# A change to a kernel

A Trainium2 kernel in Tile. Each change is traced through the code before it is run; then its result is given, and at the end why.

## The inputs

From the reference program:

~~~python
D_MODEL = 1024
BATCH = 1
SEQ = 1024
DEPTH = 1
DEC_BATCH = 8
DEC_SEQ = 8
PAST_LEN = 2048
PAGE_SIZE = 128
N_META = 16
D_FF = 2816
DN_DK = 128
DN_DV = 128
DN_HEADS = D_MODEL // DN_DV
DN_CONV = 4
DN_CHUNK = 64
SWA_HD = 128
SWA_HEADS = D_MODEL // SWA_HD
SWA_KV_HEADS = SWA_HEADS // 4
SWA_GROUP = SWA_HEADS // SWA_KV_HEADS
WINDOW = 128
SWA_BLOCK = 128
RMS_EPS = 1e-6
L2_EPS = 1e-6
DN_QK_W = DN_HEADS * DN_DK
DN_V_W = DN_HEADS * DN_DV
DN_CONV_W = 2 * DN_QK_W + DN_V_W
SWA_Q_W = SWA_HEADS * SWA_HD
SWA_KV_W = SWA_KV_HEADS * SWA_HD
IN_SIZES = (DN_CONV_W, DN_V_W, DN_HEADS, DN_HEADS, SWA_Q_W, SWA_KV_W, SWA_KV_W, D_MODEL, D_MODEL)
D_IN = sum(IN_SIZES)
kernel_name = 'hybrid_gdn_swa_macaron_step'
~~~

The reference program's inputs, by name, type and shape:

~~~text
x_prompt: float32 [1, 1024, 1024]
x_sample: float32 [8, 8, 1024]
state_dn_conv: float32 [1, 8, 3, 3072]
state_dn_ssm: float32 [1, 8, 8, 128, 128]
cache_swa_meta_k: float32 [1, 8, 16, 2, 128]
cache_swa_meta_v: float32 [1, 8, 16, 2, 128]
cache_swa_k: float32 [1, 8, 128, 2, 128]
cache_swa_v: float32 [1, 8, 128, 2, 128]
meta_tokens: float32 [16, 1024]
ffn1_norm_pre: float32 [1, 1024]
ffn1_norm_post: float32 [1, 1024]
ffn1_w_gate: float32 [1, 1024, 2816]
ffn1_w_up: float32 [1, 1024, 2816]
ffn1_w_down: float32 [1, 2816, 1024]
mix_norm_pre: float32 [1, 1024]
mix_norm_post: float32 [1, 1024]
w_in: float32 [1, 1024, 7696]
dn_conv_w: float32 [1, 4, 3072]
dn_a_log: float32 [1, 8]
dn_dt_bias: float32 [1, 8]
dn_norm_w: float32 [1, 128]
swa_sinks: float32 [1, 8]
w_out: float32 [1, 1024, 1024]
ffn2_norm_pre: float32 [1, 1024]
ffn2_norm_post: float32 [1, 1024]
ffn2_w_gate: float32 [1, 1024, 2816]
ffn2_w_up: float32 [1, 1024, 2816]
ffn2_w_down: float32 [1, 2816, 1024]
~~~

## The kernel

This version passes the check below. Parts that the changes do not touch are left out, as marked.

~~~python
import itertools
from contextlib import ExitStack, contextmanager
import numpy as np
import concourse.bass as bass
import concourse.tile as tile
from concourse import mybir
F32 = mybir.dt.float32
F32R = mybir.dt.float32r
BF16 = mybir.dt.bfloat16
AF = mybir.ActivationFunctionType
ALU = mybir.AluOpType
AX = mybir.AxisListType
PSUM = bass.MemoryType.PSUM
DRAM = bass.MemoryType.DRAM
P = 128
D = 1024
KD = D // P
DFF = 2816
NF = DFF // P
NTOK = 1104
EPS = 1e-6
TILES = [(t * 128, 128) for t in range(8)] + [(1024, 80)]
CHUNKS = [(0, 512), (512, 256), (768, 336)]
CW = 512
CHUNK_TILES = [(0, 1, 2, 3), (4, 5), (6, 7, 8)]
WHOLE = tuple((i, 0, n) for i, (_, n) in enumerate(CHUNKS))
PIECES = ((0, 0, 256), (0, 256, 256)) + WHOLE[1:]
WHERE = [(i, TILES[t][0] - CHUNKS[i][0]) for i in range(3) for t in CHUNK_TILES[i]]
def f32(ap):
    return ap.bitcast(F32)
class Ctx:
    def __init__(self, tc):
        self.tc, self.nc = tc, tc.nc
        self.n = 0
    def name(self, s):
        self.n += 1
        return f"{s}_{self.n}"
    def pool(self, es, name, bufs=1, space=None, side="left"):
        kw = {"bufs": bufs}
        if space is not DRAM:
            kw["side"] = side
        if space is not None:
            kw["space"] = space
        if space is not DRAM:
            kw["reuse_waits"] = "tile"
        return es.enter_context(self.tc.tile_pool(name=name, **kw))
    def t(self, pool, shape, dt=F32, tag=None, bufs=None):
        kw = {} if bufs is None else {"bufs": bufs}
        return pool.tile(shape, dt, tag=tag, name=self.name(tag), **kw)
def late_load(c, dst, src):
    c.tc.keep_in_program_order(c.nc.sync.dma_start(dst, src))
def bcast_rows(ap, n=P):
    return bass.AP(tensor=ap.tensor, offset=ap.offset, ap=[[0, n]] + [list(x) for x in ap.ap])
def rstd(c, pool, x, n, scale, eps, tag, dump=None):
    nc = c.nc
    r = c.t(pool, [P, 1], tag="r" + tag, bufs=2)
    if dump is None:
        dump = c.t(pool, [P, D], BF16, tag="dump", bufs=1)
    nc.scalar.activation(dump[:n], x[:n], AF.Square, accum_out=r[:n])
    nc.gpsimd.tensor_scalar(out=r[:n], in0=r[:n], scalar1=scale, scalar2=eps, op0=ALU.mult, op1=ALU.add)
    nc.gpsimd.tensor_tensor(out=r[:n], in0=r[:n], in1=c.mhalf[:n, 0:1], op=ALU.pow)
    return r
def normed(c, pool, x, n, g, dump=None):
    r = rstd(c, pool, x, n, 1.0 / D, EPS, "n", dump)
    c.nc.vector.scalar_tensor_tensor(out=x[:n], in0=x[:n], scalar=r[:n, 0:1], in1=g[:n], op0=ALU.mult, op1=ALU.mult)
# ... lines 66 to 71 left out
    ps = c.t(psum, [P, KD, P], tag="tr")
# ... lines 73 to 78 left out
def to_chunk(c, xT, t):
    col = WHERE[t][1]
    def evac(ps):
        n = ps.shape[2]
        for k in range(0, KD, 4):
            hi, lo = (x[:, k:k + 4, col:col + n] for x in xT)
            c.nc.scalar.copy(hi, ps[:, k:k + 4])
            c.nc.vector.tensor_tensor(out=lo, in0=ps[:, k:k + 4], in1=f32(hi), op=ALU.subtract)
    return evac
def mm3_steps(nc, ps, w, x, k_range, first=True, last=True):
    n = len(k_range)
    for i, (wh, wl, xh, xl) in enumerate((*w(k), *x(k)) for k in k_range):
        nc.tensor.matmul(ps, wh, xh, start=first and i == 0, stop=False)
        yield
        nc.tensor.matmul(ps, wh, xl, start=False, stop=False)
        yield
        nc.tensor.matmul(ps, wl, xh, start=False, stop=last and i == n - 1)
        yield
def mm3(*args):
    drain(mm3_steps(*args))
def drain(steps):
    for _ in steps:
        pass
def weave(*streams):
    order = sorted((a + (b - a) * (i + 0.5) / n, j) for j, (g, a, b, n) in enumerate(streams) for i in range(n))
    for _, j in order:
        next(streams[j][0], None)
    for g, *_ in streams:
        drain(g)
def chained(*gens):
    for g in gens:
        yield from g
def steps_of(g, n):
    return itertools.islice(g, n)
def new_chunk(c, pool, i):
    return tuple(c.t(pool, [P, KD, CHUNKS[i][1]], F32R, tag=f"x{x}{i}") for x in "hl")
FAST = ((0, 0), (0, 1), (1, 0))
class Ffn:
    def __init__(self, c, names, I, ntok, h_d, plain):
        self.c, self.nc, self.h_d, self.plain = c, c.nc, h_d, plain
        wg, wu, wd = (I[n] for n in names)
        self.src = {"g": wg, "u": wu, "d": wd}
        self.half = ntok // 2
        self.tail = self.half - 512
        self.parts = ((0, 256), (256, self.half))
        self.rows = [P] * 8 + [2 * self.tail]
        self.X = {p: [None, None] for p in range(1, 8)}
        self.st, self.ready, self.early, self.fin, self.late = {}, {}, {}, {}, iter(())
        self.urgent = {(1, "g")}
    def x_tiles(self, pool, p, parts):
        for i in parts:
            lo, hi = self.parts[i]
            self.X[p][i] = tuple(self.c.t(pool, [P, 4, hi - lo], F32R, tag=f"x{p}{i}{x}") for x in "hl")
    def place(self, psum, p, i, o, src, n):
        c, nc = self.c, self.nc
        ps = c.t(psum, [P, 4, P], tag="tr")
        for k in range(4):
            nc.tensor.transpose(ps[:, k, :n], src[:n, k * P:(k + 1) * P], c.ident[:n, :n])
        hi, lo = (x[:, :, o:o + n] for x in self.X[p][i])
        nc.scalar.copy(hi, ps[:, :, :n])
        nc.vector.tensor_tensor(out=lo, in0=ps[:, :, :n], in1=f32(hi), op=ALU.subtract)
    def where(self, t):
        return (1, 256, self.tail) if t == 8 else (t % 4 // 2, t % 2 * P, P)
    def left(self, psum, x, t):
        i, o, n = self.where(t)
        for p, h in ((1, 0), (2, 512)):
            self.place(psum, p, i, o, x[:, h:h + 512], n)
            yield
    def right(self, pool, psum, x, y, t):
        nc = self.nc
        i, o, n = self.where(t)
        x1, x2, y1, y2 = x[:n, 0:512], x[:n, 512:], y[:n, 0:512], y[:n, 512:]
        s = self.c.t(pool, [P, 512], tag="sum", bufs=2)[:n]
        op = lambda e, out, a, b, o: e.tensor_tensor(out=out, in0=a, in1=b, op=o)
        op(nc.vector, s, y1, y2, ALU.add)
        op(nc.vector, y1, x1, y1, ALU.subtract)
        op(nc.gpsimd, x1, s, x1, ALU.subtract)
        op(nc.gpsimd, x2, x2, x1, ALU.subtract)
        for p, src in ((4, y2), (5, s), (7, y1), (6, x1), (3, x2)):
            self.place(psum, p, i, o, src, n)
            yield
    def raw(self, kind, fs, names):
        b = [{} for _ in fs]
        for name in names:
            r, s = int(name[0]) - 1, int(name[1]) - 1
            if kind == "d":
                r, s = s, r
            for x, f in zip(b, fs):
                x[name] = self.c.t(self.rawp, [P, 512], tag="raw")
                self.nc.sync.dma_start(x[name].rearrange("p (k t) -> p k t", t=P),
                                       self.src[kind][f + s * (NF // 2)][:, 4 * r:4 * r + 4])
        return b
    def difference(self, b, name, x, y):
        if name not in b:
            b[name] = self.c.t(self.tp, [P, 512], tag="T")
            self.nc.vector.tensor_tensor(out=b[name], in0=b[x], in1=b[y], op=ALU.subtract)
        return b[name]
    def w_op(self, b, p, key=None):
        if key in self.ready:
            return self.ready.pop(key)
        c, nc, made = self.c, self.nc, lambda *a: self.difference(b, *a)
        if p == 4:
            s = b["T2"]
            nc.vector.tensor_tensor(out=s, in0=b["21"], in1=s, op=ALU.subtract)
        elif p == 7:
            s = made("T3", "22", "12")
        elif p == 5:
            s = made("T1", "12", "11")
        elif p == 6:
            made("T1", "12", "11")
            s = made("T2", "22", "T1")
        else:
            s = b[{1: "11", 2: "21", 3: "22"}[p]]
        return self.w_split(self.wp, s)
    def w_split(self, pool, s):
        hi, lo = (self.c.t(pool, [P, 512], F32R, tag=f"w{x}") for x in "hl")
        self.nc.scalar.copy(hi, s)
        self.nc.gpsimd.tensor_tensor(out=lo, in0=s, in1=f32(hi), op=ALU.subtract)
        return hi, lo
    def ahead(self, pool, tag):
        for kind in "gu":
            r = f32(self.c.t(pool, [P, KD, P], F32R, tag=tag))
            self.nc.sync.dma_start(r, self.src[kind][0])
            r = r.rearrange("p k t -> p (k t)")
            for p, name in ((1, "11"), (2, "21")):
                b = {name: r[:, 512 * (p - 1):512 * p]}
                self.ready[0, kind, p] = self.w_op(b, p)
    def view(self, ps, parts):
        return ps[:, 256 + self.parts[parts[0]][0]:256 + self.parts[parts[-1]][1]]
    def cols(self, a, parts):
        return a[:, self.parts[parts[0]][0]:self.parts[parts[-1]][1]]
    def product(self, ps, w, p, parts, first):
        for k in range(4):
            for a, b in FAST:
                for i in parts:
                    self.nc.tensor.matmul(self.view(ps, (i,)), w[a][:, k * P:(k + 1) * P], self.X[p][i][b][:, k, :],
                                          start=first and k + a + b == 0, stop=k == 3 and a == 1, skip_group_check=not first)
                yield
    def v(self, tag):
        return self.c.t(self.vp[tag], [P, self.half], tag=tag)
    def gate_up(self, f, kind, prods, b, parts=(0, 1), a_bank="A"):
        c, nc = self.c, self.nc
        st = self.st.setdefault((f, kind), {})
        for p in prods:
            w = self.w_op(b, p, (f, kind, p)) if (p, "w") not in st else st[p, "w"]
            if len(parts) == 1:
                st[p, "w"] = w
            bank = {1: a_bank, 2: a_bank, 6: "B", 7: "B", 4: "B", 5: "C", 3: "C"}[p]
            first = p not in (2, 3)
            if bank == "B" or first and bank not in st:
                st[bank] = self.c.t(self.pb[bank], [P, 1024], tag=bank)
            yield from self.product(st[bank], w, p, parts, first)
            ps, sl = self.view(st[bank], parts), lambda a: self.cols(a, parts)
            if p == 1:
                if "s" not in st:
                    st["s"] = self.v("s" + kind)
                nc.scalar.copy(sl(st["s"]), ps)
            elif p == 2:
                if kind == "g":
                    if f not in self.h11:
                        self.h11[f] = self.v("g11")
                    nc.scalar.activation(sl(self.h11[f]), ps, AF.Silu)
                else:
                    h = sl(self.h11[f])
                    nc.vector.tensor_tensor(out=h, in0=h, in1=ps, op=ALU.mult)
            else:
                out, x = {6: ("u2", "s"), 7: ("s", "u2"), 4: ("s", "s"), 3: ("u2", "u2"), 5: (None, None)}[p]
                if out:
                    if out not in st:
                        st[out] = self.v(out + kind)
                    add = nc.vector.tensor_tensor(out=st[out], in0=st[x], in1=ps, op=ALU.add)
                    if p == 6 and (f, kind) in self.urgent:
                        c.tc.keep_in_program_order(add)
                if p == 7:
                    st["u3"] = self.v("u3" + kind)
                    nc.vector.tensor_tensor(out=st["u3"], in0=st["s"], in1=self.view(st["C"], parts), op=ALU.add)
            if len(parts) == 2 and p != 6:
                next(self.late, None)
    def hidden(self, f):
        c, nc = self.c, self.nc
        g, u = self.st[f, "g"], self.st[f, "u"]
        op = lambda out, x, y, o: nc.vector.tensor_tensor(out=out, in0=x, in1=y, op=o)
        stores = []
        def times(key):
            nc.gpsimd.tensor_tensor(out=g[key], in0=g[key], in1=u[key], op=ALU.mult)
            return g[key]
        def split(p, s):
            hs = c.t(self.hsp, [P, 2, self.half], F32R, tag="hs")
            if f == NF // 2 - 1 and p not in (1, 4):
                nc.vector.tensor_copy(hs[:, 0], s)
            else:
                nc.scalar.copy(hs[:, 0], s)
            op(hs[:, 1], s, f32(hs[:, 0]), ALU.subtract)
            stores.append((self.h_d[f, p - 1].rearrange("p (x t) -> p x t", x=2), f32(hs)))
        def store(queue=nc.sync if f == NF // 2 - 1 else nc.scalar):
            for x in stores:
                queue.dma_start(*x)
            stores.clear()
        h11 = self.h11.pop(f)
        split(1, h11)
        h22 = times("u3")
        yield
        store(nc.scalar)
        split(4, h22)
        h21 = times("s")
        yield
        store(nc.scalar)
        h12 = times("u2")
        if f in self.plain:
            split(8, h21)
            yield
            store()
            split(2, h12)
            yield
            store()
            yield
            return
        s1, s2 = self.v("S1"), self.v("S2")
        op(s1, h21, h22, ALU.add)
        split(5, s1)
        yield
        store()
        op(s2, s1, h11, ALU.subtract)
        split(6, s2)
        yield
        store()
        split(2, h12)
        op(h21, h11, h21, ALU.subtract)
        yield
        store()
        split(7, h21)
        op(s2, h12, s2, ALU.subtract)
        yield
        store()
        split(3, s2)
        yield
        store()
        yield
    def open_sums(self, es, side):
        c = self.c
        one = c.pool(es, "act0", bufs=2, side=side)
        self.vp = {t: one for t in ("sg", "su", "g11")}
        self.h11 = {}
    def open_rest(self, es, side):
        two = self.c.pool(es, "act1", side=side)
        self.vp.update({t: two for t in ("u2g", "u3g", "u2u", "u3u", "S1", "S2")})
        self.hsp = self.c.pool(es, "hs", bufs=4, side=side)
    def start(self, f, split):
        b = self.early.pop(f, None) or {k: {} if (f, k, 1) in self.ready else self.raw(k, (f,), ("11", "21"))[0]
                                        for k in "gu"}
        for parts in ((0,), (1,)) if split else ((0, 1),):
            for p in (1, 2):
                for kind in "gu":
                    yield from self.gate_up(f, kind, (p,), b[kind], parts, "A" if kind == "g" else "C")
        for kind in "gu":
            for key in ("A", "C", (1, "w"), (2, "w")):
                self.st[f, kind].pop(key, None)
    def up(self, started):
        for f in range(NF // 2):
            for kind in "gu":
                b, = self.raw(kind, (f,), ("11", "12", "22", "21"))
                for p in (6, 5, 7, 4, 3) if f < started else (1, 6, 5, 7, 2, 4, 3):
                    drain(self.gate_up(f, kind, (p,), b))
                    if kind == "g" and p in (7, 4, 3):
                        key = {7: "u3", 4: "s", 3: "u2"}[p]
                        st = self.st[f, kind]
                        self.nc.scalar.activation(st[key], st[key], AF.Silu)
                    if kind == "u" and p == 7 and f < started or p == 2 and kind == "u":
                        drain(self.late)
                        self.late = self.hidden(f)
                        next(self.late)
    def values(self, hbp, group, p):
        hb = [self.c.t(hbp, [P, 2, self.half], F32R, tag="hb") for _ in group]
        for x, f in zip(hb, group):
            self.nc.sync.dma_start(f32(x), self.h_d[f, p - 1].rearrange("p (x t) -> p x t", x=2))
        return hb
    def turns(self, ds, items, parts):
        ps = {}
        for d in ds:
            self.psy.append(self.psy.pop(0))
            ps[d] = self.c.t(self.psy[-1], [P, 1024], tag="y")
        for j, (w, hb) in enumerate(items):
            for d in ds:
                for x, y in FAST:
                    for i in parts:
                        lo, hi = self.parts[i]
                        self.nc.tensor.matmul(self.view(ps[d], (i,)), w[x][:, d * P:(d + 1) * P], hb[:, y, lo:hi],
                                              start=j + x + y == 0, stop=j == len(items) - 1 and x == 1)
        for d in ds:
            yield d, self.view(ps[d], parts)
    def down(self, groups, accp, hbp):
        c, nc = self.c, self.nc
        acc = self.acc = {p: c.t(q, [P, 4, self.half], tag=f"acc{p}") for q, ps in accp for p in ps}
        dve = lambda out, x, y: nc.vector.tensor_tensor(out=out, in0=x, in1=y, op=ALU.add)
        pool = lambda out, x, y: nc.gpsimd.tensor_tensor(out=out, in0=x, in1=y, op=ALU.add)
        part = lambda p, d, parts: self.cols(acc[p][:, d], parts)
        both = (0, 1)
        for vi, group in enumerate(groups[:-1]):
            got, ahead = {}, iter(())
            if vi == 0:
                runs = (1, 2, 3, 6, 5, 7, 4)
# ... lines 380 to 409 left out
        def beside(n):
            for op, p, q in adds[n]:
                for d in range(4):
                    op(part(p, d, both), part(p, d, both), part(q, d, both))
        def block(q, column, hb, ds, parts):
            items = [(x, y) for row, h in zip("12", hb) for x, y in zip(w[row + column], h)]
            for d, v in self.turns(ds, items, parts):
                dve(part(q, d, parts), part(q, d, parts), v)
                yield
# ... lines 419 to 425 left out
        for i in range(2):
            for q, column in ((4, "1"), (5, "2")):
                for ds in ((0, 1), (2,), (3,)) if i == 0 and q == 4 else ((0,), (1,), (2,), (3,)):
                    yield from block(q, column, second, ds, (i,))
    def end(self, psum, pool, t, finish):
# ... lines 431 to 436 left out
        ps = c.t(psum, [P, KD, P], tag="tr")
        for d in range(KD):
            q = ((2, 3) if t < 4 else (4, 5))[d // 4]
            src = tl[:, d // 2, d % 2] if t == 8 else a[q][:, d % 4, t % 4 * P:t % 4 * P + P]
            nc.tensor.transpose(ps[:n, d, :], src, c.ident)
        self.fin[t] = finish(t, n, ps.rearrange("p k t -> p (k t)"), pool, psum)
        next(self.fin[t])
    def spare(self, pool, t):
        if t % 4 < 2:
            return self.c.t(pool, [P, D], tag="y")
        return self.acc[1].rearrange("p d t -> p (d t)")[:, t % 4 * D - 2 * D:t % 4 * D - D]
    def left_over(self, t, own):
        if t < 4 or t == 8:
            return own
        return self.acc[2 if t < 6 else 3].rearrange("p d t -> p (d t)")[:, t % 2 * D:t % 2 * D + D]
    def tail_steps(self, psum, pool, finish, what):
        for t in what:
            if t is None:
                pass
            elif isinstance(t, tuple):
                next(self.fin[t[0]], None)
            else:
                self.end(psum, pool, t, finish)
            yield
def post_add(c, pool, y, n, g, res, dump):
    nc = c.nc
    r = rstd(c, pool, y, n, 1.0 / D, EPS, "p", dump)
    nc.vector.scalar_tensor_tensor(out=y[:n], in0=y[:n], scalar=r[:n, 0:1], in1=g[:n], op0=ALU.mult, op1=ALU.mult)
    nc.gpsimd.tensor_tensor(out=y[:n], in0=y[:n], in1=res[:n], op=ALU.add)
def post_norm(c, pool, src, y, n, g, res):
    r = rstd(c, pool, src, n, 4.0 / D, 4.0 * EPS, "p")
    c.nc.vector.tensor_tensor(out=y[:n], in0=src[:n], in1=g[:n], op=ALU.mult)
    c.nc.vector.scalar_tensor_tensor(out=y[:n], in0=y[:n], scalar=r[:n, 0:1], in1=res[:n], op0=ALU.mult, op1=ALU.add)
# ... lines 470 to 484 left out
def load_x(c, dst, t, I):
    if t < 8:
        late_load(c, dst, I["x_prompt"][0, t * P:(t + 1) * P, :])
    else:
        late_load(c, dst[0:64], I["x_sample"].rearrange("b s d -> (b s) d"))
        late_load(c, dst[64:80], I["meta_tokens"])
def ba_weights(c, pool, I):
    raw = c.t(pool, [P, KD, 16], tag="baraw", bufs=1)
    late_load(c, raw, I["w_ba"])
    w = c.t(pool, [P, KD, 32], F32R, tag="ba", bufs=1)
    c.nc.scalar.copy(w[:, :, 0:16], raw)
    c.nc.gpsimd.tensor_tensor(out=w[:, :, 16:32], in0=raw, in1=f32(w[:, :, 0:16]), op=ALU.subtract)
    return w
NEG = -1e30
PADW = 1131
S0C, M0C = 1027, 1115
H = 8
C_IDENT, C_TRI, C_TRI8, C_BLK8, C_TRIQ, C_MNEG, C_MNEG8 = (i * P for i in range(7))
C_SMASK = 7 * P
C_BASE = C_SMASK + 8
C_BASE0 = C_BASE + 272
C_SBIAS = C_BASE0 + 144
C_W = C_SBIAS + 304
# ... lines 508 to 510 left out
    live = (r < 80)
    same = (seq[:, None] == seq[None, :]) & live[:, None] & live[None, :]
# ... lines 513 to 539 left out
class Mixer:
    def __init__(self, c, xT, I, O, es, ba_w):
        self.c, self.nc, self.xT, self.I, self.O, self.ba_w = c, c.nc, xT, I, O, ba_w
# ... lines 543 to 547 left out
        self.wp = c.pool(es, "mw", bufs=2, side="right")
        self.ek = ExitStack()
        self.pcp, self.pcs = c.pool(self.ek, "mpc", side="right"), 3
        t = lambda shape, tag, dt=F32: c.t(kp, shape, dt, tag=tag)
# ... lines 552 to 580 left out
    def key_constants(self, es):
        c, nc, I = self.c, self.nc, self.I
        kc = c.pool(es, "keysc", side="right")
        t = lambda shape, tag, dt=F32: c.t(kc, shape, dt, tag=tag)
        self.cst = t([P, C_SMASK - P], "cst")
        nc.sync.dma_start(self.cst, I["cst"][:, P:C_SMASK])
        self.ones = t([P, P], "ones")
        nc.gpsimd.memset(self.ones, 1.0)
    def k(self, col, w=P, n=P):
        c_ident = self.c.ident
        return c_ident[:n, :w] if col == C_IDENT else self.cst[:n, col - P:col - P + w]
    def ps(self, shape, tag, bufs=1):
        return self.c.t(self.psgu if tag == "gu" else self.psum, shape, tag=tag, bufs=None if tag == "gu" else bufs)
    def w_in(self, col, queue=None):
        c, nc = self.c, self.nc
        raw = c.t(self.wraw, [P, KD, P], tag="raw")
        (queue or nc.sync).dma_start(raw, self.I["w_in"][col])
        hi = c.t(self.wp, [P, KD, P], F32R, tag="wh")
        lo = c.t(self.wp, [P, KD, P], F32R, tag="wl")
        nc.scalar.copy(hi, raw)
        nc.gpsimd.tensor_tensor(out=lo, in0=raw, in1=f32(hi), op=ALU.subtract)
        return hi, lo
    def proj(self, *args, **kw):
        drain(self.proj_steps(*args, **kw))
    def proj_steps(self, col, evac, ntok=NTOK, order=WHOLE):
        w = self.ready.pop(col, None) or self.w_in(col)
        for piece in order:
            yield from self.proj_piece(w, piece, evac, ntok)
    def proj_piece(self, w, piece, evac, ntok):
        i, o, n = piece
        c0 = CHUNKS[i][0] + o
        n = min(n, ntok - c0)
        ps = self.ps([P, 512], "gu")
        yield from mm3_steps(self.nc, ps[:, :n], lambda k: (w[0][:, k], w[1][:, k]),
                             lambda k: tuple(x[:, k, o:o + n] for x in self.xT[i]), range(KD))
        evac(i, c0, n, ps)
    def ba_steps(self):
        nc, w = self.nc, self.ba_w
        for i, o, n in PIECES:
            c0 = CHUNKS[i][0] + o
            ps = self.ps([P, 512], "gu")
            for k in range(KD):
                for x in range(2):
                    nc.tensor.matmul(ps[:32, :n], w[:, k], self.xT[i][x][:, k, o:o + n], start=k + x == 0,
                                     stop=k + x == KD)
                    yield
            nc.scalar.copy(self.ba[:32, c0:c0 + n], ps[:32, :n])
    def before(self, rest):
        self.x = [{} for _ in range(H)]
        self.ba = self.c.t(self.pcp, [P, PADW + 3], tag="pc", bufs=3)
        self.ready = {8 + h: self.w_in(8 + h, self.nc.scalar) for h in range(2)}
        first = self.ba_steps(), self.keys_conv(0, PIECES), self.keys_conv(1, PIECES)
        for streams in rest:
            weave((chained(*(steps_of(g, m) for g, m in zip(first, (16, 24, 24)))), 0, 1, 64), *streams)
        self.first = first
    def gates(self, tp):
        c, nc, I, ba, kp = self.c, self.nc, self.I, self.ba, self.kp
# ... lines 638 to 711 left out
    def conv_steps(self, j, pool, tag, bufs, out, order=WHOLE):
# ... lines 713 to 717 left out
        def evac(i, c0, n, ps):
            if i < 2:
                nc.scalar.copy(pc[:, 3 + c0:3 + c0 + n], ps[:, :n])
            else:
                e = 1024 - c0
                nc.scalar.copy(pc[:, 3 + c0:3 + 1024], ps[:, 0:e])
                nc.scalar.copy(pc[:, 0:3], ps[:, e + 77:e + 80])
                nc.scalar.copy(sv[:, :, 3:11], ps[:, e:e + 64].rearrange("p (s w) -> p s w", w=8))
                nc.scalar.copy(pc[:, M0C + 3:M0C + 19], ps[:, e + 64:e + 80])
        yield from self.proj_steps(j, evac, order=order)
        pool = pool()
        st = c.t(pool, [P, 27], tag="cst", bufs=2)
        nc.gpsimd.tensor_copy(st[:, 0:24].rearrange("p (s w) -> p s w", w=3), sv[:, :, 8:11])
        nc.gpsimd.tensor_copy(st[:, 24:27], pc[:, 1024:1027])
        nc.sync.dma_start(self.O["conv"][:, j, :], st)
        cv = c.t(pool, [P, PADW], tag=tag, bufs=bufs)
        nc.gpsimd.tensor_scalar(out=cv, in0=pc[:, 0:PADW], scalar1=self.cw[:, j, 0:1], scalar2=0.0,
# ... lines 735 to 742 left out
    def pack8(self, dst, cv, meta=True):
        nc = self.nc
        nc.gpsimd.tensor_copy(dst[:, 0:64].rearrange("p (s w) -> p s w", w=8),
                              cv[:, S0C:S0C + 88].rearrange("p (s w) -> p s w", w=11)[:, :, 0:8])
        if meta:
            nc.gpsimd.tensor_copy(dst[:, 64:80], cv[:, M0C:M0C + 16])
    def keys_conv(self, h, order=WHOLE):
        return self.conv_steps(8 + h, lambda: self.kpool, "cv", 4, self.x[h], order)
    def sums(self, h):
        dt = self.x[h]["dt"] = self.c.t(self.kpool, [P, 9, P], tag="dt", bufs=3)
        self.nc.sync.dma_start(dt.rearrange("p t k -> p (t k)"), bcast_rows(self.gc_d[h].rearrange("t k -> (t k)")))
    def decays(self, h):
        nc, dt = self.nc, self.x[h]["dt"]
        nc.gpsimd.tensor_tensor(out=dt[:, 0:8, :], in0=dt[:, 0:8, :],
                                in1=self.k(C_MNEG).unsqueeze(1).to_broadcast([P, 8, P]), op=ALU.add)
        nc.gpsimd.tensor_tensor(out=dt[:80, 8, :80], in0=dt[:80, 8, :80], in1=self.k(C_MNEG8, 80, 80), op=ALU.add)
        for t in range(9):
            m = P if t < 8 else 80
            nc.scalar.activation(dt[:m, t, :m], dt[:m, t, :m], AF.Exp, bias=self.ngc[:m, t, h:h + 1])
        yield
    def keys(self, h):
# ... lines 764 to 815 left out
        for t0 in (0, 4, 8):
            products(t0)
            if t0 == 8:
                for store in ((self.dt_d[h][:, 0:8, :], dt[:, 0:8, :]), (self.dt_d[h][0:80, 8, 0:80], dt[0:80, 8, 0:80])):
                    c.tc.keep_in_program_order(nc.sync.dma_start(*store))
                for half in range(2):
                    r = slice(half * 64, half * 64 + 64)
# ... lines 823 to 825 left out
    def all_keys(self):
        c = self.c
        with ExitStack() as ek:
            self.psum = c.pool(ek, "pskeys", space=PSUM)
            self.key_constants(ek)
            self.kpool = self.qep = c.pool(ek, "keys", side="right")
            with ExitStack() as eg:
                gates = self.gates(c.pool(eg, "gt", side="right"))
                drain(self.first[0])
# ... lines 835 to 851 left out
    def lane_solve(self, a, n, size, tmp):
        nc = self.nc
        def step(j):
            w = size - 1 - j
            t = tmp[:n, 0:j * w].rearrange("p (r c) -> p r c", c=w)
            nc.vector.tensor_tensor(out=t, in0=a[:n, 0:j, j:j + 1].to_broadcast([n, j, w]),
                                    in1=a[:n, j:j + 1, j + 1:size].to_broadcast([n, j, w]), op=ALU.mult)
            nc.vector.tensor_tensor(out=a[:n, 0:j, j + 1:size], in0=a[:n, 0:j, j + 1:size], in1=t, op=ALU.add)
        return [lambda j=j: step(j) for j in range(1, size - 1)]
    def solve_steps(self, pool):
# ... lines 862 to 865 left out
        def load8():
            nc.gpsimd.memset(a8, 0.0)
            for s in range(8):
                blk = self.b8_d[8 * s:8 * s + 8, :, 8 * s:8 * s + 8]
                nc.sync.dma_start(a8[8 * s:8 * s + 8, 0:8, 0:8], blk.rearrange("r h c -> h r c"))
            nc.sync.dma_start(a8[64:72], self.b8_d[64:80, :, 64:80].rearrange("r h c -> h r c"))
        def store8():
            nc.gpsimd.memset(a8.rearrange("p r c -> p (r c)")[:, 0:256:17], 1.0)
            nc.sync.dma_start(self.l8_d.rearrange("s h r c -> (s h) r c"), a8)
        def load():
            nc.sync.dma_start(a.rearrange("p r c -> p (r c)"), self.la_d.rearrange("h t f r c -> (h t f) (r c)"))
        def store():
            nc.gpsimd.memset(a.rearrange("p r c -> p (r c)")[:, 0:4096:65], 1.0)
            nc.sync.dma_start(self.lr_d.rearrange("h t f r c -> (h t f) (r c)"), a.rearrange("p r c -> p (r c)"))
            out = self.lrt_d.rearrange("h t f r c -> (h t f) r c")
            for q in range(4):
                at = tmp.rearrange("p (r c) -> p r c", c=64)
                nc.scalar.copy(at, a[:, :, 16 * q:16 * q + 16].rearrange("p r c -> p c r"))
                nc.sync.dma_start(out[:, 16 * q:16 * q + 16, :], at)
        return ([load8] + self.lane_solve(a8, 72, 16, tmp) + [store8, load]
                + self.lane_solve(a, P, 64, tmp) + [store])
    def swa_kv(self, pool, tmp):
        c, nc, O, I = self.c, self.nc, self.O, self.I
# ... lines 889 to 896 left out
        def tokens(kind, g, fm):
            gs = slice(g * P, (g + 1) * P)
            if kind == 0:
                for cols, k in ((slice(16, 144), fm[:, 0:1024].rearrange("p (t k) -> p t k", k=P)),
                                (slice(0, 16), fm[:, 1088:NTOK].unsqueeze(1).to_broadcast([P, 8, 16]))):
                    hi, lo = (x[:, g, :, cols] for x in self.kx)
                    nc.scalar.copy(hi, k)
                    nc.gpsimd.tensor_tensor(out=lo, in0=k, in1=f32(hi), op=ALU.subtract)
                nc.gpsimd.tensor_copy(self.kn[:, g, :], fm[:, 1024:1088])
                pt = self.ps([P, 4, P], "pt", 2)
# ... lines 907 to 911 left out
            else:
                for t0 in (0, 4, 8):
# ... lines 914 to 917 left out
                    if t0 < 8:
                        hi, lo = (v[:, t0:t0 + n, gs] for v in self.vt)
                        nc.scalar.copy(hi, pt)
                        nc.vector.tensor_tensor(out=lo, in0=pt, in1=f32(hi), op=ALU.subtract)
                    if t0:
                        nc.scalar.copy(vt[:m, t0 // 8, gs], pt[:m, n - 1, :])
                    yield
        before = iter(())
        for kind, g in ((0, 0), (0, 1), (1, 0), (1, 1)):
            fm = c.t(tmp, [P, NTOK], tag="fm", bufs=2)
# ... lines 928 to 932 left out
        for new, tail, meta, win, cache in ((ktok[:, 1], ktok[:, 0], O["p_meta_k"], O["p_win_k"], "k"),
# ... lines 934 to 936 left out
            sw = O["s_win_" + cache][0]
            c.tc.keep_in_program_order(nc.sync.dma_start(sw[:, 0:120], self.I["cache_swa_" + cache][0][:, 8:P]))
            for s in range(8):
                nc.sync.dma_start(gd(sw[s, 120:P]), new[8 * s:8 * s + 8])
# ... lines 941 to 944 left out
        nc.vector.tensor_copy(self.vm, vm)
        nc.vector.tensor_tensor(out=self.vm[32:48], in0=vm[32:48], in1=f32(self.vm[32:48]), op=ALU.subtract)
    def swa_q(self, h):
        c, nc = self.c, self.nc
        def evac_q(i, c0, n, ps):
            q = c.t(self.qep, [P, CW], tag="qe", bufs=2)
            nc.scalar.activation(q[:, :n], ps[:, :n], AF.Copy, scale=P ** -0.5)
            nc.sync.dma_start(self.q_d[h][:, c0:c0 + n], q[:, :n])
        def evac_g(i, c0, n, ps):
            q = c.t(self.qep, [P, CW], tag="qe", bufs=2)
            nc.scalar.activation(q[:, :n], ps[:, :n], AF.Tanh, scale=0.5)
            nc.gpsimd.tensor_scalar(out=q[:, :n], in0=q[:, :n], scalar1=0.5, scalar2=0.5, op0=ALU.mult, op1=ALU.add)
            nc.sync.dma_start(self.sg_d[h][:, c0:c0 + n], q[:, :n])
        return self.proj_steps(32 + h, evac_q, ntok=1088), self.proj_steps(52 + h, evac_g, ntok=1088)
# ... lines 959 to 973 left out
    def swa_block(self, t, p, pool):
# ... lines 975 to 981 left out
        nc.scalar.copy(qh, q)
        nc.gpsimd.tensor_tensor(out=ql, in0=q, in1=f32(qh), op=ALU.subtract)
        kx = [x[:, g].rearrange("p t k -> p (t k)")[:, slice(k0, k0 + 272)] for x in self.kx]
        w = 144 * (t + 1) - k0
# ... lines 986 to 998 left out
        nc.gpsimd.tensor_copy(m3[:, :, 0:3:2], meta.unsqueeze(2).to_broadcast([P, 2, 2, 16]))
        nc.gpsimd.tensor_tensor(out=m3[:, :, 1], in0=meta, in1=f32(m3[:, :, 0]), op=ALU.subtract)
        yield
        sg = c.t(pool, [P, 2, P], tag="sgb", bufs=2)
# ... lines 1003 to 1008 left out
        nc.scalar.copy(pm, pt[:48, 0:2])
        ops, late = [(self.vm[:, gs], pm)], []
        yield
        parts = [(own, t, "pto")]
        if t:
            parts.append((0, t - 1, "ptp"))
        for k1, tk, tag in parts:
# ... lines 1016 to 1019 left out
            nc.scalar.copy(ph, pt[:, 0:2])
            nc.vector.tensor_tensor(out=pl, in0=pt[:, 0:2], in1=f32(ph), op=ALU.subtract)
            vh, vl = (v[:, tk, gs] for v in self.vt)
            ops += [(vh, ph), (vl, ph)]
            late.append((vh, pl))
            yield
        if not t:
            yield
        po = self.ps([P, 4, P], "po")
        for k, (v, p_) in enumerate(ops + late):
            nc.tensor.matmul(po[:, 0:2], v, p_, start=k == 0, stop=k == len(ops + late) - 1)
        nc.vector.tensor_tensor(out=sg, in0=sg, in1=po[:, 0:2], op=ALU.mult)
        nc.sync.dma_start(self.yw_d[hs, :, cols].rearrange("h p t -> p h t"), sg)
        yield
    def swa_blocks(self, pool):
        bl = [self.swa_block(t, p, pool) for p in range(4) for t in range(8)]
        part = lambda i, n: steps_of(bl[i], n) if 0 <= i < len(bl) else iter([None] * n)
        for i in range(len(bl) + 3):
            yield from part(i, 1)
            yield from part(i - 3, 1)
            yield from part(i - 2, 3)
    def swa_sample(self, g, pool, tmp):
        c, nc, I = self.c, self.nc, self.I
# ... lines 1043 to 1093 left out
    def window(self, pool, es):
        c = self.c
        self.hd, self.qep = {}, pool
        el = ExitStack()
        solve = iter(self.solve_steps(c.pool(el, "lanes", side="right")))
        n_solve = 14 + 62 + 4
        def solving(g, n, every):
            for i, _ in enumerate(g):
                if i % every == 0:
                    next(solve, lambda: None)()
                yield
        with ExitStack() as et:
            tmp = c.pool(et, "swat")
            kv = self.swa_kv(pool, tmp)
            left = next(kv)
            weave((solving(self.q1, 0, 6), 0, 1, 72), (left, 0.15, 0.95, 3))
            drain(kv)
        ss = [ExitStack(), ExitStack()]
        blocks = self.swa_blocks(pool)
        for p in range(4):
# ... lines 1114 to 1124 left out
            weave((fill, 0, 0.85 if p == 3 else 1, 146 if p == 3 else 289), (steps_of(blocks, 40 if p < 3 else 55), 0, 1, 40 if p < 3 else 55),
                  *side)
            for st in solve if p == 2 else ():
                st()
            if p > 1:
                ss[p - 2].close()
    def z_gate(self, h, pool, done=None):
        c, nc = self.c, self.nc
        Z = self.hd[h]["Z"] = c.t(pool, [P, 1088], tag="Z")
        def evac(first):
            def f(i, c0, n, ps):
                th = c.t(pool, [P, CW], tag="tz", bufs=2)
                nc.scalar.activation(th[:, :n], ps[:, :n], AF.Tanh, scale=0.5)
                nc.vector.scalar_tensor_tensor(out=Z[:, c0:c0 + n], in0=th[:, :n], scalar=1.0,
                                               in1=ps[:, :n] if first else Z[:, c0:c0 + n], op0=ALU.add, op1=ALU.mult)
            return f
# ... lines 1141 to 1149 left out
    def qv_steps(self, h, pool):
        x = self.hd[h] = {}
        yield from self.conv_steps(h, lambda: self.hq, "qv", 2, x)
        yield from self.conv_steps(16 + h, lambda: self.hq, "cv", 1, x)
    def solves8(self, pool):
        c, nc = self.c, self.nc
        self.r8 = c.t(pool, [80, H, 80], tag="r8")
        nc.gpsimd.memset(self.r8, 0.0)
        for s in range(8):
            r = slice(8 * s, 8 * s + 8)
            nc.sync.dma_start(self.r8[r, :, r], self.l8_d[s, :, 0:8, 0:8].rearrange("h r c -> r h c"))
        nc.sync.dma_start(self.r8[64:80, :, 64:80], self.l8_d[8].rearrange("h r c -> r h c"))
    def persistent(self, pool):
        c, nc = self.c, self.nc
        self.ms = [c.t(pool, [P, 8, P], tag=f"ms{i}") for i in range(1)]
        self.p8 = [c.t(pool, [64, P], tag=f"p8{i}") for i in range(2)]
        for m in self.ms + self.p8:
            nc.gpsimd.memset(m, 0.0)
    def prep(self, h, g, pool):
        c, nc = self.c, self.nc
        T = lambda shape, tag, bufs=None, dt=F32: c.t(pool, shape, dt, tag=tag, bufs=bufs)
# ... lines 1171 to 1173 left out
        R = x["R", g] = T([P, 4, P], f"R{g}")
# ... lines 1175 to 1217 left out
    def squares(self, h, cq, tiles, pool):
        c, nc = self.c, self.nc
        sq = c.t(pool, [P, P], tag="sqp")
        pt = self.ps([P, 4, P], "tr")
        for i, q in enumerate(tiles):
            nc.tensor.transpose(pt[:, i, :], q, self.k(C_IDENT))
        for i in range(len(tiles)):
            nc.scalar.activation(sq, pt[:, i, :], AF.Square, accum_out=cq[:, i:i + 1])
        nc.vector.tensor_scalar(out=cq, in0=cq, scalar1=P * EPS, scalar2=4 * EPS * P * EPS, op0=ALU.mult, op1=ALU.add)
    def prep8(self, h, pool):
        c, nc, I = self.c, self.nc, self.I
        T = lambda shape, tag, bufs=None, dt=F32: c.t(pool, shape, dt, tag=tag, bufs=bufs)
# ... lines 1230 to 1259 left out
    def chain(self, h, pool):
        c, nc = self.c, self.nc
        T = lambda shape, tag, bufs=None, dt=F32: c.t(pool, shape, dt, tag=tag, bufs=bufs)
# ... lines 1263 to 1266 left out
        def normed(o, rows, t, i, on):
            sq = T([P, P], "sq", 2)
            cq = x["cq8"] if t == 8 else x["cq", t // 4][:, t % 4:t % 4 + 1]
            nc.scalar.activation(sq[rows], o[rows], AF.Square, accum_out=so[rows, t:t + 1])
            f = T([P, 1], "f", 2)
            nc.vector.scalar_tensor_tensor(out=f[rows], in0=so[rows, t:t + 1], scalar=1.0 / P, in1=cq[rows],
                                           op0=ALU.mult, op1=ALU.add)
            nc.gpsimd.tensor_tensor(out=f[rows], in0=f[rows], in1=c.mhalf[rows, 0:1], op=ALU.pow)
            nc.scalar.activation(on[rows, i, :], o[rows], AF.Copy, scale=f[rows, 0:1])
# ... lines 1276 to 1288 left out
        S = T([P, P], "S", 3)
# ... lines 1290 to 1296 left out
        on = T([P, 1, P], "on8")
# ... lines 1298 to 1304 left out
        for t in range(8):
# ... lines 1306 to 1329 left out
            S = S2
# ... lines 1331 to 1340 left out
                pu = self.ps([P, 4, P], "on")
# ... lines 1342 to 1348 left out
    def emit(self, h, pool):
        nc = self.nc
        x = self.hd[h]
        Z = x["Z"]
        for on, t0, n, w in x["on"]:
            pt = self.ps([P, 4, P], "on")
# ... lines 1355 to 1366 left out
    def heads(self, pool, mg):
        def early(h):
            yield from self.prep8(h, pool)
            yield from self.prep(h, 0, pool)
        def early0():
            prep = self.prep(0, 0, pool)
            yield from steps_of(prep, 1)
            yield from steps_of(prep8, 1)
            self.solves8(pool)
            yield from prep
            yield from prep8
# ... lines 1378 to 1380 left out
        for h in range(H):
# ... lines 1382 to 1384 left out
            if h < H - 1:
                if h:
                    streams += [(self.qv_steps(h + 1, pool), 0, 0.5, 145), (self.z_gate(h, pool), 0.5, 1, 145)]
                else:
                    streams += [(self.qv_steps(1, pool), 0, 0.55, 145), (z0, 0.55, 1, 73)]
                streams += [(early(h + 1), 0.75 if h else 0.8, 1, 8)]
            else:
                out = self.emit(h, pool)
# ... lines 1393 to 1398 left out
    def run(self, mg, es):
        c = self.c
        self.all_keys()
        self.ek.close()
        with ExitStack() as e:
            self.psum = c.pool(e, "psswa", space=PSUM)
            self.window(c.pool(e, "swa"), es)
        with ExitStack() as e:
            self.psum = c.pool(e, "psheads", space=PSUM)
            pool = c.pool(e, "heads", side="right")
            self.persistent(pool)
            self.heads(pool, mg)
class Merge:
    def __init__(self, c, m, I, h1_d, h2_d, gain, xp, es):
        self.c, self.nc, self.m, self.I, self.h1_d, self.h2_d, self.gain = c, c.nc, m, I, h1_d, h2_d, gain
        self.xp, self.es = xp, es
        self.tr, self.w = {}, {}
    def load_w(self, i):
# ... lines 1417 to 1420 left out
        for j, k in enumerate(ks):
# ... lines 1422 to 1424 left out
            for q in range(2):
                cols = slice(q * D // 2, (q + 1) * D // 2)
                nc.scalar.copy(wh[:, cols], raw[:, cols])
                nc.gpsimd.tensor_tensor(out=wl[:, cols], in0=raw[:, cols], in1=f32(wh[:, cols]), op=ALU.subtract)
            self.w[k] = wh, wl
    def pair(self, yh, yl):
        self.nc.scalar.copy(yh[:, :, :64], f32(yl)[:, :, :64])
        self.nc.vector.tensor_tensor(out=yh[:, :, 64:], in0=f32(yl)[:, :, :64], in1=f32(yh)[:, :, :64], op=ALU.subtract)
    def pair_mm(self, ps, yh, half):
        hs = slice(half * 512, half * 512 + 512)
        for k in range(KD):
            for x in range(2):
                self.nc.tensor.matmul(ps, yh[:, k, :], self.w[k][x][:, hs], start=k + x == 0, stop=k + x == KD)
                yield
    def split(self, yh, yl, ks, n, pin=lambda op: op):
        pin(self.nc.scalar.copy(yh[:, ks, :n], f32(yl)[:, ks, :n]))
        pin(self.nc.vector.tensor_tensor(out=yl[:, ks, :n], in0=f32(yl)[:, ks, :n], in1=f32(yh)[:, ks, :n],
                                         op=ALU.subtract))
    def mm(self, ps, yh, yl, half, n, ks, first=True, last=True):
        hs = slice(half * 512, half * 512 + 512)
        return mm3_steps(self.nc, ps[:n], lambda k: (yh[:, k, :n], yl[:, k, :n]),
                         lambda k: (self.w[k][0][:, hs], self.w[k][1][:, hs]), ks, first, last)
    def begin(self):
# ... lines 1448 to 1452 left out
        nc.sync.dma_start(f32(yl)[:, ks, :], self.m.y_d[0][ks, :, 0:P].rearrange("h p t -> p h t"))
        self.split(yh, yl, ks, P, c.tc.keep_in_program_order)
        yield
        self.ps0 = [self.m.ps([P, 512], "gu") for _ in range(2)]
# ... lines 1457 to 1460 left out
    def begin_last(self, y):
        c, nc = self.c, self.nc
        yh, yl = self.y0
        nc.scalar.copy(yh[:, H - 1], y)
        nc.vector.tensor_tensor(out=yl[:, H - 1], in0=y, in1=f32(yh)[:, H - 1], op=ALU.subtract)
        yield
        for half in range(2):
            drain(self.mm(self.ps0[half], yh, yl, half, P, range(H - 1, H), False, True))
        self.o0 = f32(c.t(self.first, [P, H, P], F32R, tag="yh")).rearrange("p h t -> p (h t)")
        for half in range(2):
            nc.scalar.copy(self.o0[:, half * 512:half * 512 + 512], self.ps0[half])
        yield
    def finish(self, t, n, o, dump):
        c, nc, pool = self.c, self.nc, self.pool
        t0 = TILES[t][0]
        res = c.t(pool, [P, D], tag="res")
        nc.sync.dma_start(res[:n], self.h1_d[t0:t0 + n])
        post_add(c, pool, o, n, self.gain("mix_norm_post", pool), res, dump)
        nc.sync.dma_start(self.h2_d[t0:t0 + n], o[:n])
        normed(c, pool, o, n, self.gain("ffn2_norm_pre", pool), res)
        self.o[t] = o
        if t in (2, 8):
            self.kept[t] = c.t(self.f2_d, [P, D], tag="kept", bufs=2)
            nc.sync.dma_start(self.kept[t][:n], o[:n])
    def feed(self, t):
        if t in (4, 5):
            return self.f2.right(self.pool, self.f2.ptr, self.o[t - 4], self.o[t], t), 5
        return self.f2.left(self.f2.ptr, self.o[t], t), 2
    def rest(self):
        pool, right = self.pool, self.f2.right
        x2, x8, y8 = (f32(self.c.t(pool, [P, H, P], F32R, tag=tag)).rearrange("p h t -> p (h t)")
                      for tag in ("yl", "yl", "yh"))
        n = self.f2.tail
        for x, src in ((x2, self.kept[2]), (x8[:n], self.kept[8][:n]), (y8[:n], self.kept[8][n:2 * n])):
            self.nc.sync.dma_start(x, src)
        yield from right(pool, self.f2.ptr, x2, self.o[6], 6)
        yield from self.feed(3)[0]
        yield from right(pool, self.f2.ptr, x8, y8, 8)
        yield from right(pool, self.f2.ptr, self.o[3], self.o[7], 7)
    def load(self, t):
        c, nc, pool = self.c, self.nc, self.pool
        n = min(TILES[t][1], 1088 - TILES[t][0])
        yl = c.t(pool, [P, H, P], F32R, tag="yl")
        y = self.m.y_d[t - t % 4]
        nc.sync.dma_start(f32(yl)[:, :, :n], y[:, :, t % 4 * P:t % 4 * P + n].rearrange("h p t -> p h t"))
        yh = c.t(pool, [P, H, P], F32R, tag="yh")
        if n == 64:
            self.pair(yh, yl)
        else:
            self.split(yh, yl, slice(0, H), n)
        return yh, yl, n
    def tile_(self, t, yh, yl, n, o):
# ... lines 1513 to 1526 left out
    def run(self, f2, es):
# ... lines 1528 to 1530 left out
        self.f2_d = c.pool(es, "keptd", space=DRAM)
        pso = ExitStack()
        self.psum = c.pool(pso, "pso", space=PSUM, side="right")
        order = (0, 4, 1, 5, 2, 8, 6, 3, 7)
        y = self.load(order[1])
        self.finish(0, P, self.o0, c.t(self.pool, [P, H, P], F32R, tag="yh").rearrange("p h t -> p (h t)"))
        for i in range(1, 9):
# ... lines 1538 to 1540 left out
            done = []
            if i > 1 and order[i - 2] != 6:
                g, n = self.feed(order[i - 2])
                done = [(g, 0.6, 0.95, n)]
# ... lines 1545 to 1547 left out
def body(tc, I, O):
    nc = tc.nc
    with ExitStack() as es:
# ... lines 1551 to 1553 left out
        dp = c.pool(es, "scratch", space=DRAM)
        ex, em, ew, e1 = ExitStack(), ExitStack(), ExitStack(), ExitStack()
        c.ident = c.t(cp, [P, P], tag="ident")
        nc.scalar.dma_start(c.ident, I["cst"][:, C_IDENT:C_IDENT + P])
# ... lines 1558 to 1562 left out
        def gain(name, pool):
            if name not in gains:
                gains[name] = c.t(pool, [P, D], tag="g_" + name, bufs=1)
                late_load(c, gains[name], bcast_rows(I[name][0]))
            return gains[name]
        h1_d = c.t(dp, [NTOK, D], tag="h1_d")
        h2_d = c.t(dp, [1088, D], tag="h2_d")
        GROUPS = ((0, 1), (2, 3, 4), (5, 6), (7, 8), (9, 10))
        f1 = Ffn(c, ("ffn1_w_gate", "ffn1_w_up", "ffn1_w_down"), I, NTOK,
                 c.t(dp, [NF // 2, 8, P, NTOK], tag="hid1"), GROUPS[-1])
        f2 = Ffn(c, ("ffn2_w_gate", "ffn2_w_up", "ffn2_w_down"), I, 1088,
                 c.t(dp, [NF // 2, 8, P, 1088], tag="hid2"), GROUPS[-1])
        ea, ea1, eb, ep = ExitStack(), ExitStack(), ExitStack(), ExitStack()
        for p in (3, 4, 2, 7, 5, 6, 1):
            f1.x_tiles(c.pool(ea, f"xs{p}", side="right"), p, (0, 1))
        f1.wp = c.pool(ea, "w", bufs=5)
        f1.open_sums(ea, "left")
        f1.pb = dict.fromkeys("AC", c.pool(ea, "pac", space=PSUM))
# ... lines 1581 to 1587 left out
            def load(t):
                x = xs[t] = c.t(xin, [P, D], tag=f"x{t}" if t in order[:5] else "x", bufs=1 if t in order[:5] else 2)
                if abs(t) < 8:
                    nc.sync.dma_start(x, I["x_prompt"][0, t * P:(t + 1) * P, :])
                elif t < 0:
                    nc.sync.dma_start(x[:h], flat[:h])
                else:
                    nc.sync.dma_start(x[:64 - h], flat[h:])
                    nc.sync.dma_start(x[64 - h:h], I["meta_tokens"])
                if t == 0:
                    gain("ffn1_norm_pre", xin)
            def norm(t):
                normed(c, xin, xs[t], h if abs(t) == 8 else P, gains["ffn1_norm_pre"])
# ... lines 1601 to 1641 left out
        def finish1(t, n, ps, pool, psum):
            res = c.t(pool, [P, D], tag="res")
            load_x(c, res, t, I)
            y = f1.spare(pool, t)
            post_norm(c, pool, ps, y, n, gain("ffn1_norm_post", pool), res)
            t0 = TILES[t][0]
            nc.sync.dma_start(h1_d[t0:t0 + n], y[:n])
            yield from pre_norm(c, pool, psum, y, f1.left_over(t, res), n, gain("mix_norm_pre", pool),
                                to_chunk(c, uT[WHERE[t][0]], t))
# ... lines 1651 to 1686 left out
        f2.pb = dict.fromkeys("AC", c.pool(ea, "pac", space=PSUM))
# ... lines 1688 to 1734 left out
def lay_out(inp):
# ... lines 1736 to 1751 left out
    a["sink_rows"] = np.ascontiguousarray(np.tile(np.repeat(a["swa_sinks"][0].reshape(2, 4), 8, axis=1), (1, 4)).T)
# ... lines 1753 to 1755 left out
_OUTS = {
# ... lines 1757 to 1761 left out
def kernel(**inputs):
# ... lines 1763 to 1766 left out
    I = {k: nc.dram_tensor(f"in_{k}_dram", a.shape, mybir.dt.from_np(a.dtype), kind="ExternalInput").ap()
         for k, a in arrays.items()}
    O = {k: nc.dram_tensor(f"out_{k}_dram", s, F32, kind="ExternalOutput").ap() for k, s in _OUTS.items()}
# ... lines 1770 to 1779 left out
~~~

## The check

Each version is built for the chip and then run in the instruction-level simulator with its race detector on. The run must end, and the outputs must be finite and agree with the reference within bounds. A version can fail by a data race, a semaphore race, a deadlock, NaN or inf, wrong values, a read of memory that it has not written, or a refusal by the build. The simulator fills memory that was never written with NaN and refuses most reads of bytes that still belong to an earlier tile. Tile gives a tile its slot at its first write; tiles of one tag take their slots in the order in which the code first writes them, while other ready work may be reordered; a deadlock over slots is found when the kernel is built.

## Change 1, to the kernel above

~~~diff
--- before.py
+++ after.py
@@ -1,5 +1,5 @@
 import itertools
-from contextlib import ExitStack, contextmanager
+from contextlib import ExitStack, nullcontext
 import numpy as np
 import concourse.bass as bass
 import concourse.tile as tile
@@ -123,8 +123,7 @@
         self.parts = ((0, 256), (256, self.half))
         self.rows = [P] * 8 + [2 * self.tail]
         self.X = {p: [None, None] for p in range(1, 8)}
-        self.st, self.ready, self.early, self.fin, self.late = {}, {}, {}, {}, iter(())
-        self.urgent = {(1, "g")}
+        self.st, self.ready, self.early, self.fin, self.late, self.begun = {}, {}, {}, {}, iter(()), None
     def x_tiles(self, pool, p, parts):
         for i in parts:
             lo, hi = self.parts[i]
@@ -217,7 +216,7 @@
     def v(self, tag):
         return self.c.t(self.vp[tag], [P, self.half], tag=tag)
     def gate_up(self, f, kind, prods, b, parts=(0, 1), a_bank="A"):
-        c, nc = self.c, self.nc
+        nc = self.nc
         st = self.st.setdefault((f, kind), {})
         for p in prods:
             w = self.w_op(b, p, (f, kind, p)) if (p, "w") not in st else st[p, "w"]
@@ -247,13 +246,14 @@
                     if out not in st:
                         st[out] = self.v(out + kind)
                     add = nc.vector.tensor_tensor(out=st[out], in0=st[x], in1=ps, op=ALU.add)
-                    if p == 6 and (f, kind) in self.urgent:
-                        c.tc.keep_in_program_order(add)
+                    if p == 6:
+                        self.sixth = add.ins
                 if p == 7:
                     st["u3"] = self.v("u3" + kind)
                     nc.vector.tensor_tensor(out=st["u3"], in0=st["s"], in1=self.view(st["C"], parts), op=ALU.add)
             if len(parts) == 2 and p != 6:
-                next(self.late, None)
+                with self.c.tc.issue_after(self.sixth) if p == 5 and (f, kind) == self.begun else nullcontext():
+                    next(self.late, None)
     def hidden(self, f):
         c, nc = self.c, self.nc
         g, u = self.st[f, "g"], self.st[f, "u"]
@@ -334,6 +334,7 @@
             for key in ("A", "C", (1, "w"), (2, "w")):
                 self.st[f, kind].pop(key, None)
     def up(self, started):
+        self.begun = started - 1, "g"
         for f in range(NF // 2):
             for kind in "gu":
                 b, = self.raw(kind, (f,), ("11", "12", "22", "21"))
~~~

### Trace

1. Hunks in order.
 - Import: `contextmanager` becomes `nullcontext`.
 - `Ffn.__init__`: `urgent` goes and `begun = None` arrives.
 - `gate_up` prologue: `c` is no longer bound.
 - `gate_up`, product 6: `keep_in_program_order(add)` is replaced by `self.sixth = add.ins`. The add writes tag `u2g` or `u2u` and reads PSUM bank tag B.
 - `gate_up` end: the step of `self.late` after product 5 of `self.begun` runs inside `issue_after(self.sixth)`.
 - `up`: `self.begun = started - 1, "g"`.
 No shape, PSUM bank or index changes.

2. Names. Is `c` still used in `gate_up`? The printed body uses `self.c.t(self.pb[bank], ...)`, `self.v(...)`, `nc` and now `self.c.tc`. The only bare `c` was in the removed line, so this closes. `contextmanager` has no printed use, and whether omitted lines use it cannot be seen. `nullcontext()` is a legal context manager, and the conditional expression after `with` parses as one expression.

3. Is `self.sixth` bound before it is read? `start` calls products 1 and 2 only, while `self.begun` is `None`, so the condition is false there. In `up`, the order for `f < started` is `(6, 5, 7, 4, 3)`. Product 6 sets `sixth` in the preceding `gate_up` call, and product 5 reads it. It is therefore the add of the same (f, kind). That closes.

4. When does the block contain anything? The calls `up(started)` are in omitted lines. With `started = 1`, `begun` is (0, "g") and `late` is `iter(())` as initialised, so the block is empty. With `started = 2`, `begun` is (1, "g"), the pair that `urgent` named, and `act0` with `bufs=2` for `sg`, `su` and `g11` has room for two started fs. This second case needs the trace.

5. Steps of `hidden(0)`, by hand, with `started = 2`.
 - f=0, kind u, product 7: the old late is drained, then `self.late = self.hidden(f)` and `next`. Step 1 is `split(1, h11)` and h22.
 - Product 4: step 2 is `split(4, h22)` and h21.
 - Product 3: step 3 is `h12 = times("u2")`, then `op(s1, h21, h22, ALU.add)` and `split(5, s1)`. f=0 is not in `GROUPS[-1]`, (9, 10), so it takes the long path.
 - f=1, kind g, product 6: no `next`, because of `p != 6`. The add is traced.
 - f=1, kind g, product 5: step 4 is `store()`, `op(s2, s1, h11, ALU.subtract)` and `split(6, s2)`, now inside the block.
 - Product 7: step 5 has `split(2, h12)`.
 - Product 4: step 6 has `split(7, h21)` and `op(s2, h12, s2, ALU.subtract)`.

6. Which instructions get the new edge? The block covers step 4 only. `sixth` is on VectorE, so the edges go to `op(s2, s1, h11, ...)` and to the lo subtraction of `split(6, s2)`. The copy in `split` is on ScalarE for f=0 and is free. The stores have no edge. Both VectorE instructions must be queued behind the add.

7. What does the add itself need? It is `out=st[out]` with `out = "u2"`. For (1, "g"), `st` has no "u2", since `start` makes only s, the banks and the weights, so `st[out] = self.v("u2g")` is a new tile and this add is its first write. Its slot comes from `vp["u2g"]`, set by `two = self.c.pool(es, "act1", side=side)`. `pool` defaults to `bufs=1`, and `v` passes no `bufs`. So tag `u2g` has one slot.

8. Who holds that slot? The f=0 tile `st[0, "g"]["u2"]` does. `times("u2")` returns `g[key]`, so `h12` is that tile. Its readers include `split(2, h12)` in step 5 and `op(s2, h12, s2, ALU.subtract)` in step 6. A release depends on every accessor of the tile, also those traced after the add. Thus the add for (1, "g") cannot take its slot until the step 6 subtraction has been placed.

9. Can step 6 go before the add? Its subtraction reads s2, the `S2` tile that step 4 writes with `op(s2, s1, h11, ...)`. That is a read-after-write on the same tile. By step 6 above, the step 4 write has an edge to the add. The chain is: the add needs the `u2g` slot; the slot needs `op(s2, h12, s2)`; that needs the step 4 write of s2; and that must follow the add. This is a cycle. NoSync does not help, because it still requires the add to be queued earlier on VectorE, which works as a strict FIFO per the Trainium skill's PSUM page.

10. Did the former code have the same cycle through `keep_in_program_order(add)`? That call's exact reach is not printed. It cannot have held step 4 behind the add while `u2g` had one slot, since the version passes. So either it orders less than that, or an omitted line gives `u2g` another slot through `vp`. The printed `open_rest` gives one. The new call has a stated effect: an edge from each instruction on that engine.

11. Other fs. The context is entered once per `up`. Elsewhere the add waits for its slot while steps 4 to 6 of the previous f go first, as the scheduler may reorder them. Those trips stay free of the cycle. `u3g` is reused at product 7; its former tile h22 is last read in step 3, outside the block. Bank B is read by the add and its data dependence is unchanged.

12. Data hazards. A NoSync edge removes no semaphore, and the dropped call changed order only. RAW, WAR and PSUM bank dependencies come from tile accesses, so values, written bytes and space stay as they were. No race arises from the printed lines.

13. Weighing. The one fault found is the slot cycle at (1, "g"), certain on every schedule if an `up` is called with 2 and `u2g` keeps its one printed slot. The omitted call argument and a possible unseen change to `vp` leave room for a pass. The forecast is that the build will report a deadlock over the `u2g` slot.

Verdict before the run: it deadlocks (chance of passing: 31 in 100).

### Result

The version deadlocked.

~~~text
DeadlockException: Deadlock detected!
Tile u2g_201_1165 (needed by I-1166, InstTensorTensor from kernel.py::248) is waiting for a slot of tag 'u2g' of pool 'act1' (bufs=1); all of that tag's slots are held by u2g_150_813.
Tile raw_284_1752 (needed by I-1753, InstDMACopy from kernel.py::167) is waiting for a slot of tag 'raw' of pool 'raw' (bufs=8); all of that tag's slots are held by raw_221_1316, raw_247_1496, raw_248_1498, raw_249_1500, raw_250_1502, raw_281_1746, raw_282_1748, raw_283_1750.
Tile B_214_1246 (needed by I-1247, InstMatmult from kernel.py::213) is waiting for a slot of tag 'B' of pool 'pb' (bufs=2); all of that tag's slots are held by B_200_1140, B_209_1207.
Tile wh_238_1424 (needed by I-1426, InstTensorCopy from kernel.py::194) is waiting for a slot of tag 'wh' of pool 'w' (bufs=5); all of that tag's slots are held by wh_212_1242, wh_216_1278, wh_225_1324, wh_229_1355, wh_233_1387.
Tile T_266_1609 (needed by I-1610, InstTensorTensor from kernel.py::173) is waiting for a slot of tag 'T' of pool 'T' (bufs=3); all of that tag's slots are held by T_224_1322, T_256_1540, T_257_1542.
If the tiles on a line above must be live at the same time, raise bufs= for their tag or give some of them another tag.
  line 1771, in kernel: with tile.TileContext(nc, schedule_with_timeline_sim=True) as tc:
~~~

## Trying a fix

Steps 8 and 9 hold: `u2g_201_1165` is first written by I-1166, which is `self.sixth` for (1, "g"), and `u2g_150_813` is h12 of `hidden(0)`, in the one slot of tag `u2g` in `act1`. The repair must give the add a slot freed by step 3, without more space.

~~~diff
--- before.py
+++ after.py
@@ -245,5 +245,5 @@
                 if out:
                     if out not in st:
-                        st[out] = self.v(out + kind)
+                        st[out] = self.v(out + "gu"[(f + (kind == "u")) % 2])
                     add = nc.vector.tensor_tensor(out=st[out], in0=st[x], in1=ps, op=ALU.add)
                     if p == 6:
~~~

For f=1, kind g takes tag `u2u`, whose f=0 tile is last read by `times("u2")` in step 3, before the add. Kind u takes `u2g`, freed by step 6 during the g products. The same alternation holds for every later f. The two tags have one shape and likely one pool, so no space is added. The edge on step 4 stays. The remaining risk is a left-out use of these tags or a second cycle behind the first. Chance of passing: 85 in 100.

The patched version passed the check.

The run confirms that the alternating tag breaks the cycle in the build; the patched version was not run on a chip. The patch cures the fault and keeps the block. It gives up slack: the (1, "u") add now waits for the last h12 reader. "The repair must give the add a slot freed by step 3" is too strong: a second `u2g` slot, if space allows, is another place. The printed `open_rest` puts both tags in one pool; whether a left-out line changes that cannot be seen.

## Why change 1 failed

The rule comes from the code and the message: an order edge must not put work that a slot's release needs behind the write that waits for the slot. Before the change no printed edge put the fourth step of `hidden(0)` behind the add. The add could wait for its slot while the h12 readers went first. `keep_in_program_order(add)` likely did not hold that step behind the add, since the original kernel passed with one slot.

On a chip. The build stops while the instructions are being ordered, so no program exists and nothing reaches a chip.

The trace in hindsight. The forecast was right. Steps 7 to 9 decided it, and they hold. Step 4 rested on an unprinted argument of `up`; the deadlock makes 2 likely, since 1 leaves the block empty. Step 10 left open a second slot through `vp`; the message's `bufs=1` for pool `act1` closes that. Step 10's reading of what `keep_in_program_order` reaches remains an inference. Step 12 named no second fault, and the pass of the patched version, with the edge still in place, showed none.

To carry over. When a change queues helper instructions behind a tile's first write, list every access, reads and writes, of the tile that must give up its slot, and check whether any of them, or a producer they depend on, is among the queued instructions.
